# A change to a kernel

A Trainium2 kernel in raw Bass. Each change is traced through the code before it is run; then its result is given, and at the end why.

## The inputs

From the reference program:

~~~python
D_MODEL = 1024
BATCH = 1
SEQ = 512
DEPTH = 1
DEC_BATCH = 1
DEC_SEQ = 64
PAST_LEN = 512
CHUNK = 64
SSM_WIDTH = D_MODEL
SSM_GROUP = 16
SSM_GROUPS = SSM_WIDTH // SSM_GROUP
SSM_STATE = 64
N_HEADS = 16
HEAD_DIM = 64
N_KV_HEADS = 4
Q_PER_KV = N_HEADS // N_KV_HEADS
ATT_WIDTH = N_HEADS * HEAD_DIM
KV_WIDTH = N_KV_HEADS * HEAD_DIM
WINDOW = 128
WIN_CHUNKS = WINDOW // CHUNK
N_MEM = 256
X_HEADS = 4
X_HEAD_DIM = D_MODEL // X_HEADS
X_WIDTH = X_HEADS * X_HEAD_DIM
D_FF = 4 * D_MODEL
EPS = 1e-6
NEG_INF = -1e30
OFF_Q = SSM_WIDTH
OFF_K = OFF_Q + ATT_WIDTH
OFF_V = OFF_K + KV_WIDTH
OFF_GS = OFF_V + KV_WIDTH
OFF_GA = OFF_GS + D_MODEL
IN_WIDTH = OFF_GA + D_MODEL
kernel_name = "hybrid_s5_swa_streaming_step"
~~~

The reference program's inputs, by name, type and shape:

~~~text
x_prompt: float32 [1, 512, 1024]
x_sample: float32 [1, 64, 1024]
mem_prompt: float32 [1, 256, 1024]
cache_win_k: float32 [1, 1, 128, 4, 64]
cache_win_v: float32 [1, 1, 128, 4, 64]
state_ssm_re: float32 [1, 1, 64, 64]
state_ssm_im: float32 [1, 1, 64, 64]
cache_mem_k: float32 [1, 1, 256, 4, 256]
cache_mem_v: float32 [1, 1, 256, 4, 256]
norm_mix_pre: float32 [1, 1024]
norm_mix_post: float32 [1, 1024]
w_in: float32 [1, 1024, 4608]
ssm_a_re: float32 [1, 64, 64]
ssm_a_im: float32 [1, 64, 64]
ssm_log_dt: float32 [1, 64]
ssm_b_re: float32 [1, 64, 64, 16]
ssm_b_im: float32 [1, 64, 64, 16]
ssm_c_re: float32 [1, 64, 16, 64]
ssm_c_im: float32 [1, 64, 16, 64]
ssm_d: float32 [1, 1024]
w_glu: float32 [1, 1024, 1024]
attn_sinks: float32 [1, 16]
p_ssm: float32 [1, 1024, 1024]
p_att: float32 [1, 1024, 1024]
w_out: float32 [1, 1024, 1024]
norm_x_pre: float32 [1, 1024]
norm_x_post: float32 [1, 1024]
norm_mem: float32 [1, 1024]
w_xq: float32 [1, 1024, 1024]
w_xk: float32 [1, 1024, 1024]
w_xv: float32 [1, 1024, 1024]
w_xo: float32 [1, 1024, 1024]
norm_ff_pre: float32 [1, 1024]
norm_ff_post: float32 [1, 1024]
w_ff1: float32 [1, 1024, 4096]
w_ff2: float32 [1, 4096, 1024]
~~~

## The kernel

This version passes the check below. Parts that the changes do not touch are left out, as marked.

~~~python
import math
from contextlib import ExitStack
import concourse.bass as bass
from concourse import mybir
F32 = mybir.dt.float32
F32R = mybir.dt.float32r
I32 = mybir.dt.int32
ACT = mybir.ActivationFunctionType
ALU = mybir.AluOpType
AX = mybir.AxisListType
P = 128
D = 1024
KT = D // P
TP, TS = 512, 64
TT = TP + TS
HT = TT // 2
EPS = 1e-6
NMEM = 256
CH = 64
NKV, HD = 4, 64
KV = NKV * HD
# ... lines 22 to 31 left out
T_Z, T_PATT, T_GLU, T_PSSM, T_WOUT = 0, 36, 44, 52, 60
T_XK, T_XV, T_XQ, T_XO, T_FF = 68, 76, 84, 92, 100
QUARTERS = 4
T_END = T_FF + 16 * QUARTERS
AHEAD = 3
SSM_SLABS = {m: list(range(12 + 3 * m, 15 + 3 * m)) for m in range(8)}
# ... lines 38 to 40 left out
class Chain:
    def __init__(self, eng, sem):
        self.eng, self.sem, self.base, self.k, self.i, self.per = eng, sem, 0, 0, None, 0
    def __call__(self, ins):
        self.k += 1
        ins.then_inc(self.sem, 1)
        self.eng.wait_ge(self.sem, self.base + self.k + (0 if self.i is None else self.i * self.per))
# ... lines 48 to 54 left out
def build(nc, a):
    ds = bass.ds
    ctx = ExitStack()
    with ctx:
        def at(off, name, shape, dt=F32):
            with ExitStack() as s:
                if off:
                    s.enter_context(nc.sbuf_tensor(f"below_{name}", [P, off // 4], F32))
                return s.enter_context(nc.sbuf_tensor(name, shape, dt))
        X0 = 5120
# ... lines 65 to 93 left out
        aH = at(A0, "aH", [P, KT, TT], F32R)
        aL = at(A0 + KT * TT * 4, "aL", [P, KT, TT], F32R)
        wraw = [at(W0 + s * 4096, f"wraw{s}", [P, KT, P]) for s in range(2)] + [at(S0 + 32768, "wraw2", [P, KT, P])] + \
               [at(Z0 + 8 * TT * 4 + s * 4096, f"wraw{3 + s}", [P, KT, P]) for s in range(2)]
        wH = [at(W0 + (2 + s) * 4096, f"wH{s}", [P, KT, P], F32R) for s in range(4)]
        wL = [at(W0 + (6 + s) * 4096, f"wL{s}", [P, KT, P], F32R) for s in range(4)]
# ... lines 100 to 103 left out
        q4 = at(Q0, "q4", [P, 4, TT // CH, 2 * CH])
# ... lines 105 to 158 left out
        cv = nxt("cv", [P, KV])
# ... lines 160 to 163 left out
        fout = nxt("fout", [PAIRS, 4, P])
        pta = [nxt(f"pta{b}", [P, 8, P]) for b in range(2)]
        ptb = [nxt(f"ptb{b}", [P, 4, P]) for b in range(2)]
# ... lines 167 to 172 stand in the diff
        gsig = at(S0 + 36864 + 2 * TT * 4, "gsig", [P, 2, TT])
        mmH = at(K0, "mmH", [P, KT, NMEM], F32R)
        mmL = at(S0 + 36864, "mmL", [P, KT, NMEM], F32R)
        memr = [at(X0 + i * 4096, f"memr{i}", [P, D]) for i in range(2)]
        memn = [at(X0 + 8192 + i * 4096, f"memn{i}", [P, D]) for i in range(2)]
# ... lines 178 to 189 left out
        pt_at = ((X0, X0 + 4096), (X0 + 8192, X0 + 12288), (S0 + 32768, S0 + 36864))
# ... lines 191 to 198 left out
        xh = at(S0 + 46080, "xh", [P, D])
# ... lines 200 to 204 left out
        g4 = at(X0 + 4096, "g4", [P, D])
        gff = at(S0 + 36864, "gff", [P, D])
        comb = at(Q0 + 8192, "comb", [P, 4, 4 * P])
        s_at = (X0, X0 + 9216, Z0 + 34816)
        sumH = [at(o, f"sumH{i}", [P, 4, HT], F32R) for i, o in enumerate(s_at)]
        sumL = [at(o + 4608, f"sumL{i}", [P, 4, HT], F32R) for i, o in enumerate(s_at)]
        stmp = at(Z0 + 34816 + 4608, "stmp", [P, 4, HT])
        p_1 = at(N0 + 9216, "p_1", [P, HT])
        p_16 = at(N0 + 10368, "p_16", [P, HT])
        p_165 = at(S0 + 50176, "p_165", [P, HT])
        ndump = [at(X0 + 8192, "ndump0", [P, D]), at(X0 + 12288, "ndump1", [P, D])]
        half_s = [[at(X0 + 16384, "h00", [P, 512]), at(S0 + 50176, "h01", [P, 512])],
                  [at(N0, "h10", [P, 512]), at(N0 + 2048, "h11", [P, 512])]]
        dump = at(S0, "dump", [P, 10, 512])
        s1 = at(N0, "s1", [P, 4, 512])
        s1h = at(N0 + 8192, "s1h", [P, 512])
        gp = ctx.enter_context(nc.psum_tensor("gp", [P, 4, 512], F32))
# ... lines 222 to 229 stand in the diff
        def by_time(ap):
            return ap.rearrange("p (s c) -> p c s", s=SB)
        def sem(name):
            return ctx.enter_context(nc.semaphore(name))
# ... lines 234 to 245 left out
        mem_loaded = [sem(f"mem_loaded{s}") for s in range(2)]
# ... lines 247 to 252 left out
        wl_done = sem("wl_done")
        gemm_done = sem("gemm_done")
        evac_act = sem("evac_act")
        evac_dve = sem("evac_dve")
        in_h = sem("in_h")
        in_l = sem("in_l")
# ... lines 259 to 286 left out
        y_ps = sem("y_ps")
# ... lines 288 to 297 left out
        s_read = sem("s_read")
# ... lines 299 to 305 left out
        rden_ready = sem("rden_ready")
        rdenx_ready = sem("rdenx_ready")
        sc_cleared = sem("sc_cleared")
# ... lines 309 to 314 stand in the diff
        mmh_done = sem("mmh_done")
        mml_done = sem("mml_done")
        memr_used = sem("memr_used")
# ... lines 318 to 388 left out
        T_OUT = (T_WOUT, T_XO)
        TURN_BANK = (sp_[:, 2:4], sp_[:, 2:4], sp_[:, 2:4], gp[:, 0:2])
        MIX_BANK = (gp[:, 0:2], sp_[:, 2:4], sp_[:, 0:2], sp_[:, 2:4])
# ... lines 392 to 397 stand in the diff
        PAIR = {"g0": gp[:, 0:2], "g1": gp[:, 2:4], "s": sp_[:, 2:4]}
        def raw_slot(t):
            if t >= T_FF + 16 and (t - T_FF) % 16 < 8:
# ... lines 401 to 456 left out
        IN_X0, IN_ATT, IN_Y, IN_Y2, IN_MIX, IN_FF = (8 * n for n in range(6))
        N_RAW = 16
        ACT_BEFORE = {T_Z: 0, T_PATT: 36, T_GLU: 36, T_PSSM: 44, T_XK: 44, T_XQ: 52}
        DVE_BEFORE = {T_Z: 0, T_PATT: 0, T_GLU: 8, T_PSSM: 8, T_WOUT: 16, T_XK: 16, T_XQ: 16, T_XO: 24, T_FF: 24}
        block = ctx.enter_context(nc.Block())
        @block.sync
        def _(sp):
            def load_w(t, s, src):
                if not isinstance(t, int):
                    sp.wait_ge(wl_done, t - 1)
                elif t >= 2:
                    assert s == raw_slot(t)
                    sp.wait_ge(wl_done, slot_free(t))
# ... lines 470 to 501 left out
            for t0, name in ((T_PATT, "p_att"), (T_GLU, "w_glu"), (T_PSSM, "p_ssm"), (T_WOUT, "w_out"), (T_XK, "w_xk"),
                             (T_XV, "w_xv"), (T_XQ, "w_xq"), (T_XO, "w_xo")):
                for j in range(8):
                    if t0 in (T_WOUT, T_XK, T_XV, T_XO):
# ... lines 506 to 508 left out
                        else:
                            sp.wait_ge(wl_done, slot_free(t0 + j))
                        sp.dma_start(wraw[w][:].rearrange("p (k a) c -> p k (a c)", k=2),
                                     w_of[name][:, 2 * i:2 * i + 2, 512 * c:512 * c + 512]).then_inc(w_loaded[w], 16)
                    else:
                        load_w(t0 + j, j % 2, w_of[name][:, :, j * P:(j + 1) * P])
                    if t0 == T_PATT and j == 0:
                        sp.wait_ge(tab_ps, 8)
                        sp.dma_start(cv[:], a["cache_win_v"][0, 0].rearrange("w h d -> w (h d)")).then_inc(cache_loaded, 16)
                        sp.dma_start(ck[:], a["cache_win_k"][0, 0].rearrange("w h d -> w (h d)")).then_inc(cache_loaded, 16)
                    if t0 == T_PATT and j == 3:
# ... lines 520 to 527 left out
                    if t0 == T_PATT and j >= 3:
                        load_gate = j - 3
                        if load_gate == 0:
# ... lines 531 to 539 stand in the diff
                    if t0 == T_GLU and j < 7:
# ... lines 541 to 546 stand in the diff
                        sp.dma_start(gate[:, n % 2], gates[n - 8]).then_inc(gate_loaded[n % 2], 16)
                    if t0 == T_WOUT and j == 4:
                        sp.wait_ge(in_l, IN_MIX + KT)
                        for dst, vec, done in ((g1, "norm_mix_post", g1_loaded), (g2, "norm_x_pre", g2_loaded)):
                            sp.dma_start(dst[:], a[vec][0].partition_broadcast(P)).then_inc(done, 16)
                        sp.dma_start(xT[:], a["x_prompt"][0].rearrange("(u p) d -> p u d", p=P)).then_inc(res_loaded, 16)
                        sp.dma_start(xh[0:TS], a["x_sample"][0]).then_inc(res_loaded, 16)
                    if t0 == T_XO and j == 4:
                        sp.wait_ge(xo_ps, 4)
                        for dst, vec, done in ((g3, "norm_x_post", g3_loaded), (g4, "norm_ff_pre", g4_loaded),
                                                (gff, "norm_ff_post", gff_loaded)):
                            sp.dma_start(dst[:], a[vec][0].partition_broadcast(P)).then_inc(done, 16)
                    if t0 == T_XK and j == 4:
                        sp.wait_ge(gemm_done, T_XK)
                        sp.dma_start(smk[:], a["cache_mem_k"][0, 0].rearrange("(m p) h d -> p m (h d)", p=P)).then_inc(smk_loaded, 16)
                    if t0 == T_XQ and j == 5:
                        sp.wait_ge(xnr_ready, 5)
                        sp.dma_start(smv[:], a["cache_mem_v"][0, 0].rearrange("(m p) h d -> p m (h d)", p=P)).then_inc(smv_loaded, 16)
            for q in range(QUARTERS):
                for j in range(8):
# ... lines 567 to 572 left out
                    if p >= 2:
                        sp.wait_ge(wl_done, operand_at(q, p - 2, "RB1"))
                        sp.wait_ge(comb_ready, comb_at(q, p - 2, "T4"))
                    elif p == 0:
                        sp.wait_ge(wl_done, slot_free(t))
# ... lines 578 to 580 left out
                    else:
                        sp.wait_ge(wl_done, operand_at(q - 1, 3, "RB1"))
# ... lines 583 to 587 left out
                for j in range(8):
                    c, i = j // 4, j % 4
                    t = T_FF + 8 + 16 * q + j
                    if q and j < 2:
                        sp.wait_ge(wl_done, operand_at(q, 2, "RB1"))
                        sp.wait_ge(comb_ready, comb_at(q, 2, "T4"))
                    else:
                        sp.wait_ge(wl_done, slot_free(t))
                    if q == QUARTERS - 1 and j == 4:
                        sp.wait_ge(wl_done, operand_at(q, 3, "T4"))
# ... lines 598 to 611 left out
        def _(pool):
# ... lines 613 to 656 left out
            def out_table(m):
                if m >= 3:
                    pool.wait_ge(y_ps, m - 2)
# ... lines 660 to 685 left out
            pool.wait_ge(in_h, KT)
# ... lines 687 to 697 left out
            pool.wait_ge(gemm_done, T_PATT)
            for half in range(2):
                there = slice(64 - 64 * half, 128 - 64 * half)
                g.tensor_copy(kx[64 * half:64 * half + 64], z[there, 16:18, :]).then_inc(kx_ready, 1)
                pool.wait_ge(kx_ready, half + 1)
# ... lines 703 to 706 left out
            for half in range(2):
                there = slice(64 - 64 * half, 128 - 64 * half)
                g.tensor_copy(ksx[64 * half:64 * half + 64], ks[there]).then_inc(kx_ready, 1)
                pool.wait_ge(kx_ready, half + 3)
# ... lines 711 to 717 left out
            def combine(q, p):
                ra, rb = pair_raw(p)
                t = T_FF + 16 * q + 2 * p
                def free(name):
                    if p:
                        pool.wait_ge(wl_done, operand_at(q, p - 1, name))
                    elif q > 1:
                        pool.wait_ge(wl_done, operand_at(q - 1, 3, name))
# ... lines 726 to 758 left out
        def _(act):
            seq = Chain(act, act_seq)
            s_ = nc.scalar
            def split_h(t, j):
                s = j % 4
                if isinstance(t, int):
                    w = raw_slot(t)
                    act.wait_ge(w_loaded[w], 16 * raw_uses(t))
                else:
                    w = j % 2
                    act.wait_ge(w_loaded[w], 8 * (t - w) + 16)
                if not isinstance(t, int):
                    act.wait_ge(gemm_done, t - 3)
                elif t >= T_FF + 16 and 8 <= (t - T_FF) % 16 < 11:
                    act.wait_ge(gemm_done, product_at((t - T_FF) // 16, 3, ("RA1", "T3", "T3")[(t - T_FF) % 16 - 8]))
                elif t >= 4:
                    act.wait_ge(gemm_done, g_count(t - 3))
                s_.activation(wH[s][:], wraw[w][:], ACT.Copy).then_inc(wh_done, 1)
            def result(j):
                return gp[:, 2 * (j % 2):2 * (j % 2) + 2, 0:HT]
            def halves(ap):
                return ap.rearrange("p (h c) -> p h c", h=2)
# ... lines 781 to 791 left out
            def row_h(i):
                t0, n = tok[i]
# ... lines 794 to 796 left out
                last.then_inc(xh_done, 1) if i < 4 else last.then_inc(in_h, KT)
# ... lines 798 to 810 left out
            def cut_h(dst, src):
                n_raw[0] += 1
                act.wait_ge(raw_ready, n_raw[0])
                s_.activation(dst, src, ACT.Copy).then_inc(in_h, 1)
            def evac_z(t, j):
# ... lines 816 to 826 left out
                elif t < 8:
                    s_.activation(z[:, t, :].rearrange("p (s h c) -> p h c s", s=SB, h=2),
                                  result(j).rearrange("p h (c s) -> p h c s", s=SB), ACT.Copy).then_inc(evac_act, 1)
                else:
                    s_.activation(halves(z[:, t, :]), result(j), ACT.Copy).then_inc(evac_act, 1)
# ... lines 832 to 882 left out
            def xt_copy(m):
                act.wait_ge(tab_ps, m + 1)
                s_.activation(xt[:].rearrange("p c (a s) q -> p (c a) (s q)", a=2), sp_[:, :, 0:2 * P], ACT.Copy).then_inc(xtab_cp, 1)
                if m >= 2:
                    act.wait_ge(y_ps, m - 1)
                s_.activation(toep[m % 2][:].rearrange("p (b c) -> p b c", b=2), sp_[:, 0:2, T0:T0 + 64], ACT.Copy).then_inc(toep_cp, 1)
            def evac_gate(t, j, n):
# ... lines 890 to 892 left out
                s_.activation(halves(sq[:, j % 2]), result(j), ACT.Copy).then_inc(evac_act, 1)
# ... lines 894 to 938 left out
            def band_step(n, b, wide=True, c0=0):
                for h in range(2):
                    if wide:
                        act.wait_ge(pt_ps, 2 * n + h + 1)
                        s_.activation(pta[b][:, 4 * h:4 * h + 4, :],
                                      sp_[:, 0, :].rearrange("p (i c) -> p i c", i=4), ACT.Copy).then_inc(pta_cp, 1)
                    if c0 is not None:
                        soften(n + 1, 1 - b, c0, h)
                act.wait_ge(inv_ps, n + 1)
                if not isinstance(n, int) or n:
                    act.wait_ge(att_done, n)
                s_.activation(inv[:].rearrange("p r c -> p (r c)"), sp_[:, 3, :], ACT.Copy).then_inc(inv_cp, 1)
            for half in range(2):
                soften(0, 0, 128, half)
            act.wait_ge(va_ps, 7)
            s_.activation(fout[:].rearrange("p (b i) c -> p b (i c)", b=2), sp_[0:PAIRS, 0:2, 0:2 * P], ACT.Copy).then_inc(va_cp, 1)
            band_step(0, 0, wide=False, c0=64)
            band_step(1, 1)
# ... lines 957 to 976 stand in the diff
                    for k in range(KT):
                        s_.activation(z[:, k, :], z[:, k, :], ACT.Gelu_apprx_tanh).then_inc(gelu_done, 1)
                    act.wait_ge(gelu_done, 8)
                s_.activation(bH[:, j, :].rearrange("p (c s) -> p c s", s=SB), by_time(z[:, j, :]), ACT.Copy).then_inc(in_h, 1)
                if j:
                    gate_sig(j)
            for j in range(8):
                split_h(T_GLU + j + AHEAD, j + AHEAD)
                act.wait_ge(gemm_done, T_GLU + j + 1)
                s_.activation(halves(raw[:, j % 2]), result(j), ACT.Sigmoid).then_inc(evac_act, 1)
                cut_h(aH[:, j, :], sq[:, j % 2])
                if j in (1, 2):
                    gate_sig(7 + j)
            for j in range(8):
                split_h(T_PSSM + j + AHEAD, j + AHEAD)
# ... lines 992 to 994 left out
            def mem_norm(i):
                act.wait_ge(mem_loaded[i], 16)
# ... lines 997 to 1005 left out
            def square_out(g, c, u, n):
                act.wait_ge(*out_done(g, c, u))
                src = out_tile(g, c, u)
                done, i = ((ss0_ready, 0), (ss1_ready, 1))[c]
                s_.activation(ndump[g][0:src.shape[0], 0:512], src, ACT.Square, accum_out=stat(i, u)).then_inc(done, 1)
                act.wait_ge(done, 5 * g + n)
# ... lines 1012 to 1020 left out
            def rows_h(g, u, n):
                act.wait_ge(rows_ps, 5 * g + n)
                t0, rows = row_tokens(u)
# ... lines 1024 to 1052 left out
            def evac_mem(n):
                act.wait_ge(gemm_done, T_XK + 4 * n + 4)
                dst = mk if n < 2 else mv
                for m in range(2):
                    s_.activation(dst[:, m, 512 * (n % 2):512 * (n % 2) + 512], KV_BANK[n][m], ACT.Copy).then_inc(evac_act, 1)
# ... lines 1058 to 1168 left out
            def operand_h(q, p, name):
# ... lines 1170 to 1183 left out
                s_.activation(wH[i][:, k0:k1, :], operand_source(p, name), ACT.Copy).then_inc(wh_done, 1)
            def pair_square(q, p, e):
                j = 2 * p + e
                n = 8 * q + 2 * p + 2 - e
                act.wait_ge(evac_dve, DVE_BEFORE[T_FF] + n)
                r = raw[:, e] if e else raw[:, e, HT:TT]
                seq(s_.activation(r, r, ACT.Relu))
                act.wait_ge(in_l, IN_FF + n - 2)
# ... lines 1192 to 1195 left out
                s_.activation(fH[:, j, 0:TT], sq[:, e], ACT.Copy).then_inc(in_h, 1)
            def out_11(q, p):
                act.wait_ge(gemm_done, product_at(q, p, "RA1"))
                s_.activation(raw[:, 0, 0:HT], PAIR_BANK[p % 2][0], ACT.Relu).then_inc(out11_done, 1)
            def keep_p1(q, p):
                act.wait_ge(gemm_done, product_at(q, p, "RA0"))
                if p:
                    act.wait_ge(evac_dve, DVE_BEFORE[T_FF] + 8 * q + 2 * p - 1)
                s_.activation(p_1[:], PAIR_BANK[p % 2][0], ACT.Copy).then_inc(p1_ready, 1)
            def sum_h(i):
# ... lines 1206 to 1209 left out
                dst = bH[:, 0:4, HT:TT] if i == 1 else sumH[(0, 1, 0, 2)[i - 1]][:]
# ... lines 1211 to 1261 left out
        def _(dve):
            seq = Chain(dve, dve_seq)
            v = nc.vector
            def split_l(t, j):
                w, s = raw_slot(t) if isinstance(t, int) else j % 2, j % 4
                dve.wait_ge(wh_done, w_count(t + 1) if isinstance(t, int) else t + 1)
                v.tensor_tensor(wL[s][:], wraw[w][:], wH[s][:], ALU.subtract).then_inc(wl_done, 1)
            def result(j):
                return gp[:, 2 * (j % 2):2 * (j % 2) + 2, 0:HT]
            def halves(ap):
                return ap.rearrange("p (h c) -> p h c", h=2)
            n_in = [0]
            def cut_l(dst, src, h):
                n_in[0] += 1
                dve.wait_ge(in_h, n_in[0])
                v.tensor_tensor(dst, src, h, ALU.subtract).then_inc(in_l, 1)
# ... lines 1278 to 1297 left out
            def row_l(i):
                t0, n = tok[i]
                dve.wait_ge(xh_done, i + 1) if i < 4 else dve.wait_ge(in_h, KT)
# ... lines 1301 to 1304 left out
                last.then_inc(xl_done, 1) if i < 4 else last.then_inc(in_l, KT)
# ... lines 1306 to 1432 left out
            def y_out(m):
                dve.wait_ge(y_ps, m + 1)
                u = z[:, m, :].rearrange("p (s c) -> p s c", s=SB)
                v.scalar_tensor_tensor(u, u, gains[:, 8 * G_D + m:8 * G_D + m + 1], y_slot, ALU.mult, ALU.add).then_inc(y_evac, 1)
            def ssm_step(m):
                t0 = SSM_SLABS[m][0] + AHEAD
# ... lines 1439 to 1449 left out
            dve.wait_ge(gemm_done, T_PATT)
# ... lines 1451 to 1453 left out
            def score(n, b, c0, between=None):
# ... lines 1455 to 1465 left out
                for half in range(2):
                    if half and between:
                        between()
                    even, odd = (4 * half, 4 * half + 2), (4 * half + 1, 4 * half + 3)
                    for i in odd:
                        last = keys(i, 128, 192, 0, sink[:, i:i + 1], (mstat if c0 < 128 else mxw)[:, i:i + 1])
                    if c0 < 128:
                        seq(last)
                    for i in even:
                        last = keys(i, c0, 192, c0, sink[:, i:i + 1], mxw[:, i:i + 1])
                    if c0 < 128:
                        for i in odd:
                            last = keys(i, c0, 128, 64 + c0, mstat[:, i:i + 1], mxw[:, i:i + 1])
                last.then_inc(s_read, 1)
                dve.wait_ge(s_read, n + 1)
                v.tensor_tensor(esink[:, b, :], sink[:], mxw[:], ALU.subtract)
                v.tensor_scalar(negm[:, b, :], mxw[:], -1.0, None, ALU.mult).then_inc(m_ready, 1)
            def band_step(n, b):
                def copy_narrow():
                    dve.wait_ge(pt_ps, 2 * n + 2)
                    v.tensor_copy(ptb[b][:].rearrange("p r c -> p (r c)"), sp_[:, 1, :]).then_inc(ptb_cp, 1)
                dve.wait_ge(es_ready, n + 1)
                seq(v.tensor_tensor(den[:, b, :], den[:, b, :], esink[:, b, :], ALU.add))
                v.reciprocal(rden[:, b, :], den[:, b, :]).then_inc(rden_ready, 1)
                if n < 7:
                    score(n + 2, b, 0, copy_narrow)
                else:
                    copy_narrow()
                dve.wait_ge(inv_cp, n + 1)
                dve.wait_ge(o_ps, n + 1)
                v.tensor_tensor(q4[:, :, ds(n, 1), :].rearrange("p r o c -> p r (o c)"),
                                sp_[:, 2, :].rearrange("p (r c) -> p r c", r=4), inv[:], ALU.mult).then_inc(att_done, 1)
# ... lines 1498 to 1516 stand in the diff
                split_l(T_GLU + j + AHEAD, j + AHEAD)
                dve.wait_ge(evac_act, ACT_BEFORE[T_GLU] + j + 1)
                dve.wait_ge(in_l, n_in[0])
                v.tensor_tensor(sq[:, j % 2].rearrange(natural, s=SB), raw[:, j % 2].rearrange(natural, s=SB), by_time(z[:, j, :]),
                                ALU.mult).then_inc(raw_ready, 1)
                cut_l(aL[:, j, :], sq[:, j % 2], aH[:, j, :])
            for j in range(8):
                split_l(T_PSSM + j + AHEAD, j + AHEAD)
                dve.wait_ge(gsig_ready, 8 + j + 1)
                dve.wait_ge(gemm_done, T_PSSM + j + 1)
                v.tensor_tensor(halves(sq[:, j % 2]), result(j), halves(gsig[:, j % 2]), ALU.mult).then_inc(evac_dve, 1)
                dve.wait_ge(evac_dve, 8 + j + 1)
                dve.wait_ge(in_l, n_in[0])
                v.tensor_tensor(raw[:, j % 2], sq[:, j % 2], m1[:, j, :], ALU.add).then_inc(raw_ready, 1)
                n_in[0] += 1
                dve.wait_ge(in_h, n_in[0])
                v.tensor_tensor(uH[:, j, TT:TT + TS], raw[:, j % 2, TP:TT], uH[:, j, TP:TT], ALU.subtract)
                v.tensor_tensor(uL[:, j, :], raw[:, j % 2, 0:TP], uH[:, j, 0:TP], ALU.subtract).then_inc(in_l, 1)
            def mem_scale(i):
                dve.wait_ge(mn_ready, i + 1)
                seq(v.reciprocal(memss[:, 4 + i:5 + i], memss[:, 2 + i:3 + i]))
                v.tensor_scalar(memn[i][:], memr[i][:], memss[:, 4 + i:5 + i], None, ALU.mult).then_inc(memr_used, 1)
# ... lines 1539 to 1568 left out
            def rows_l(g, u, n):
                dve.wait_ge(bh_done, 5 * g + n)
                t0, rows = row_tokens(u)
                yH, yL = ((aH, aL), (bH, bL))[g]
                v.tensor_tensor(yL[:, :, t0:t0 + rows].rearrange("p (b k) q -> p b k q", b=2),
                                ROW_BANKS[g][u].rearrange("p b (k q) -> p b k q", k=4)[:, :, :, 0:rows],
                                yH[:, :, t0:t0 + rows].rearrange("p (b k) q -> p b k q", b=2), ALU.subtract).then_inc(bl_done, 1)
# ... lines 1576 to 1644 left out
            for j in range(8):
# ... lines 1646 to 1654 left out
                v.tensor_copy(halves(xq[:, j, :]), result(j)).then_inc(evac_dve, 1)
# ... lines 1656 to 1709 left out
            def evac_unit(q, c, n):
# ... lines 1711 to 1715 left out
                dst = s_tile(u) if q == 3 and c == 1 else o_tile(u, c)
                if q == 0:
                    v.tensor_copy(dst, FF2_BANK[c][u]).then_inc(ff2_evac, 1)
                else:
                    v.tensor_tensor(dst, o_tile(u, c), FF2_BANK[c][u], ALU.add).then_inc(ff2_evac, 1)
# ... lines 1721 to 1733 left out
            def operand_l(q, p, name):
                dve.wait_ge(wh_done, operand_at(q, p, name))
                i, k0, k1 = operand_place(p, name)
                v.tensor_tensor(wL[i][:, k0:k1, :], operand_source(p, name), wH[i][:, k0:k1, :], ALU.subtract).then_inc(wl_done, 1)
            def pair_low(q, p, e):
                j = 2 * p + e
                dve.wait_ge(in_h, n_in[0] + 8 * q + 2 * p + 2 - e)
                v.tensor_tensor(fH[:, j, TT:TT + TS], sq[:, e, TP:TT], fH[:, j, TP:TT], ALU.subtract)
                v.tensor_tensor(fL[:, j, :], sq[:, e, 0:TP], fH[:, j, 0:TP], ALU.subtract).then_inc(in_l, 1)
# ... lines 1743 to 1855 left out
        def _(pe):
            mm = nc.tensor.matmul
            tr = nc.tensor.transpose
            def gemm(t, j, xh, xl, free, ready=None, cols=((0, HT), (HT, HT)), middle=None):
                pe.wait_ge(wl_done, t + 1)
                if free is not None:
                    pe.wait_ge(*free)
                s, b = j % 4, 2 * (j % 2)
                for k in range(KT):
                    if middle and k == KT // 2:
                        middle()
                    if ready is not None:
                        pe.wait_ge(in_l, ready + k + 1)
                    for w, y in ((wH[s], xh), (wH[s], xl), (wL[s], xh)):
                        for h, (c0, n) in enumerate(cols):
                            last = mm(gp[:, b + h, 0:n], w[:, k, :], y[:, k, c0:c0 + n],
                                      start=(k == 0 and w is wH[s] and y is xh),
                                      stop=(k == KT - 1 and w is wL[s]))
                last.then_inc(gemm_done, 1)
            def first_slabs(h):
                for t in range(2):
                    c0, n = ((0, 256), (256, 320))[h]
                    if h == 0 and t == 0:
                        for done, w, y in (((wh_done, 1), wH[0], aH), ((xl_done, 2), wH[0], aL), ((wl_done, 1), wL[0], aH)):
                            pe.wait_ge(*done)
# ... lines 1881 to 1887 left out
                    if h == 0:
                        pe.wait_ge(wl_done, t + 1)
# ... lines 1890 to 1897 left out
            def turn_rows(i):
                t0, n = tok[i]
# ... lines 1900 to 1917 left out
            pe.wait_ge(in_l, IN_X0 + KT)
            first_slabs(1)
            def z_slab(t, j, ready=None):
                free = (evac_act, 2 if t == 2 else t - 1)
# ... lines 1922 to 1978 left out
            def outputs(m):
# ... lines 1980 to 1996 left out
                last.then_inc(y_ps, 1)
# ... lines 1998 to 2003 left out
            def band_scores(n, b, c0, keys):
                pe.wait_ge(kx_ready, 4 if n == 8 else 2)
                if n >= 1:
                    pe.wait_ge(s_read, n)
# ... lines 2008 to 2032 left out
            pe.wait_ge(evac_act, T_PATT)
# ... lines 2034 to 2054 left out
            def spread_inverse(n, b):
                pe.wait_ge(rdenx_ready, n + 1)
                if n >= 1:
                    pe.wait_ge(att_done, n)
                for kv in range(4):
                    last = tr(sp_[:, 3, kv * P:(kv + 1) * P], rdenx[:, 2 * kv:2 * kv + 2, :].rearrange("p a d -> p (a d)"), ident[:])
                last.then_inc(inv_ps, 1)
# ... lines 2062 to 2068 stand in the diff
                if n >= 1:
                    pe.wait_ge(ptb_cp, n)
                for h in range(2):
                    if h and scores:
                        if n == 0:
                            keep_turning(4)
                        scores()
                    if wide and (n > 1 or h):
                        pe.wait_ge(pta_cp, 2 * n - 2 + h)
                    for kv in (2 * h, 2 * h + 1):
                        for par in range(2):
                            if wide:
                                q = 2 * (kv % 2) + par
                                last = tr(sp_[:, 0, q * P:(q + 1) * P], sc[b][:, 2 * kv + par, 64 * par:64 * par + P], ident[:])
                    for kv in (2 * h, 2 * h + 1):
                        both = sc[b][:, 2 * kv:2 * kv + 2, :].rearrange("p a c -> p (a c)")
# ... lines 2085 to 2090 stand in the diff
                    else:
                        pe.wait_ge(ptb_cp, n + 1)
                    for kv in range(4):
                        c = slice(kv * HD, (kv + 1) * HD)
                        for par in range(2):
                            dst = sp_[64 * par:64 * par + 64, 2, kv * P:(kv + 1) * P]
                            st = dict(start=(kv == 0 and (piece == "wide" or not wide)),
                                      stop=(kv == 3 and piece == "narrow"), skip_group_check=True)
                            if piece == "wide":
                                last = mm(dst, v_wide(c), pta[b][:, 2 * kv + par, :], tile_position=(0, 64 * par), **st)
                            else:
                                r = slice(64 * par, 64 * par + 64)
                                last = mm(dst, v_narrow(c, par), ptb[b][r, kv, :], tile_position=(64 * par, 64 * par), **st)
                last.then_inc(o_ps, 1)
            def v_pair(n):
                return lambda c: vp[:, n, c]
            def v_one(n):
                return lambda c, par: vp[64:128, n - 1 if n else 8, c] if par else vp[0:64, n, c]
# ... lines 2109 to 2115 left out
            band_step(0, 0, False, None, v_one(0), lambda: band_scores(2, 0, 0, k_keys(2, 0)))
            band_step(1, 1, True, v_pair(8), v_one(1), lambda: band_scores(3, 1, 0, k_keys(3, 0)))
            for n in range(2, 6):
# ... lines 2119 to 2143 stand in the diff
            for j in range(8):
                free = (evac_act, ACT_BEFORE[T_PSSM] + j - 1) if j < 2 else (evac_dve, 8 + j - 1)
                gemm(T_PSSM + j, j, aH, aL, free, IN_Y2 if j == 0 else None)
# ... lines 2147 to 2153 left out
            def by_token(dst, s, k, kk, u, yH=fH, yL=fL):
                if u == "h":
                    passes = [(yH[:, k, TP:TT + TS], w) for w in (wH[s], wL[s])]
                else:
                    c0 = slice(u * P, (u + 1) * P)
                    passes = [(yH[:, k, c0], wH[s]), (yH[:, k, c0], wL[s]), (yL[:, k, c0], wH[s])]
# ... lines 2160 to 2163 left out
            def fold_half(g, c):
# ... lines 2165 to 2169 left out
                mm(FOLD_BANK[g][c], fold[:, 0:TS], half_s[g][c][:], start=True, stop=True).then_inc(fold_ps, 1)
# ... lines 2171 to 2183 left out
            for i in range(4):
                pe.wait_ge(wl_done, T_WOUT + i + 1)
                for kk, u in [(kk, u) for kk in range(2) for u in ("h", 0, 3, 1, 2)] if i < 3 else [(kk, u) for u in UNITS for kk in range(2)]:
                    k = 2 * i + kk
                    if u == "h":
                        pe.wait_ge(in_l, IN_MIX + k + 1)
                    if k == 0 and u in ("h", 1):
                        pe.wait_ge(evac_dve, 15 if u == "h" else 16)
# ... lines 2192 to 2198 left out
            for i in range(2):
                pe.wait_ge(wl_done, T_WOUT + 4 + i + 1)
# ... lines 2201 to 2209 left out
            pe.wait_ge(wl_done, T_WOUT + 8)
# ... lines 2211 to 2229 left out
            for j in range(16):
                n, i = j // 4, j % 4
                pe.wait_ge(wl_done, T_XK + j + 1)
# ... lines 2233 to 2261 left out
            def head_scores(h):
                pe.wait_ge(evac_dve, DVE_BEFORE[T_XQ] + 2 * h + 2)
# ... lines 2264 to 2322 left out
            for j in range(8):
                free = (evac_act, ACT_BEFORE[T_XQ] + 2 * (j - 1)) if j < 2 else (evac_dve, DVE_BEFORE[T_XQ] + j - 1)
# ... lines 2325 to 2332 left out
            pe.wait_ge(evac_dve, DVE_BEFORE[T_XQ] + 7)
# ... lines 2334 to 2343 left out
            for i in range(4):
                pe.wait_ge(wl_done, T_XO + i + 1)
# ... lines 2346 to 2353 left out
            for i in range(2):
                pe.wait_ge(wl_done, T_XO + 4 + i + 1)
# ... lines 2356 to 2366 left out
            pe.wait_ge(wl_done, T_XO + 8)
# ... lines 2368 to 2376 left out
            def first_ff1(j, h):
                c0, n = ((0, 256), (256, 320))[h]
# ... lines 2379 to 2427 left out
            def pair_products(q, p):
                lower = slice(0, HT)
                upper = slice(HT, TT)
# ... lines 2431 to 2538 left out
~~~

## The check

Each version is built for the chip and then run in the instruction-level simulator with its race detector on. The run must end, and the outputs must be finite and agree with the reference within bounds. A version can fail by a data race, a semaphore race, a deadlock, NaN or inf, wrong values, a read of memory that it has not written, or a refusal by the build. The simulator fills memory that was never written with NaN and refuses most reads of bytes that still belong to an earlier tile. The race detector takes semaphore waits and drains, with what follows from them, as order. Queue order serves between TensorE's matmuls and transposes, except in the row-tile case below; on another engine it does not order a compute instruction's write after an earlier compute instruction's read, whatever the distance. It also counts as data races, when nothing orders them, two engines on one PSUM bank and 32-partition quadrant, reads included; two matmuls from different row tiles of one tiling mode into one bank and quadrant; and two Pool instructions in which different Q7 cores both read or both write the same 16 partitions, the cores being counted from each operand's start partition. A wait on an engine's compute instruction covers its earlier compute instructions. Most reads of SBUF or PSUM bytes last written under another tensor's name are refused, padding included.

## Change 1, to the kernel above

~~~diff
--- before.py
+++ after.py
@@ -167,6 +167,8 @@
         rdenx = nxt("rdenx", [P, 8, HD])
         cidi = at(S0, "cidi", [P, NB], I32)
         m1 = at(Q0, "m1", [P, KT, TT])
+        eH = at(X0, "eH", [P, KT, 4 * CH], F32R)
+        eL = at(X0 + 8192, "eL", [P, KT, 4 * CH], F32R)
         bH = at(S0, "bH", [P, KT, TT], F32R)
         bL = at(S0 + KT * TT * 4, "bL", [P, KT, TT], F32R)
         gate = at(S0 + 36864, "gate", [P, 2, TT])
@@ -222,8 +224,14 @@
         sp_ = ctx.enter_context(nc.psum_tensor("sp", [P, 4, 512], F32))
         gates = nc.dram_tensor("gates_scratch", (16, P, TT), F32).ap()
         x2_away = nc.dram_tensor("x2_scratch", (P, 4, D), F32).ap()
-        def att_slab(k):
-            return q4[:, k // 2, :, (k % 2) * CH:(k % 2 + 1) * CH]
+        def late_slab(k):
+            return q4[:, k // 2, 4:9, (k % 2) * CH:(k % 2 + 1) * CH]
+        def early_slabs(half):
+            return q4[:, :, 0:4, half * CH:half * CH + CH]
+        def early(tile, half):
+            return tile[:].rearrange("p (r h) (n q) -> p h r n q", h=2, q=CH)[:, half]
+        def late(tile, k):
+            return tile[:, k, 4 * CH:].rearrange("p (n q) -> p n q", q=CH)
         Y0, T0 = 2 * NB, 3 * NB
         v_slot = [sp_[:, :, c * NB:(c + 1) * NB] for c in range(2)]
         y_slot = sp_[:, :, Y0:Y0 + NB]
@@ -309,6 +317,8 @@
         inv_ps = sem("inv_ps")
         inv_cp = sem("inv_cp")
         att_done = sem("att_done")
+        eh_ready = sem("eh_ready")
+        el_ready = sem("el_ready")
         gsig_ready = sem("gsig_ready")
         mn_ready = sem("mn_ready")
         mm_ps = sem("mm_ps")
@@ -392,6 +402,8 @@
         KV_BANK = [[gp[:, 2 * (n % 2) + m, :] for m in range(2)] for n in range(4)]
         FIRST = (gp[:, 0], gp[:, 2], gp[:, 3], gp[:, 1])
         SECOND = (sp_[:, 2], sp_[:, 3], sp_[:, 0], sp_[:, 1])
+        PATT_BANK = [(gp[:, j, 0:256], sp_[:, j, 0:320]) for j in range(4)] + \
+                    [(gp[:, 2 * (j % 2), 0:256], gp[:, 2 * (j % 2) + 1, 0:320]) for j in range(4)]
         ROW_BANKS = ({0: sp_[:, 0:2], 1: sp_[:, 0:2], "h": sp_[:, 2:4], 2: sp_[:, 0:2], 3: sp_[:, 2:4]},
                      {0: sp_[:, 0:2], 1: sp_[:, 2:4], "h": sp_[:, 0:2], 2: sp_[:, 2:4], 3: sp_[:, 0:2]})
         FF1_PAIR = [[None, None, None, None, "g1", "g0", "s", "g1"]] + [["s", "g0", "g1", "s", "g0", "g1", "s", "g1"]] * 3
@@ -531,9 +543,6 @@
                             for s in range(2):
                                 sp.wait_ge(gate_stored[s], 16 * 8)
                             sp.wait_ge(att_done, 9)
-                            sp.wait_ge(y_ps, 8)
-                            for i in range(2):
-                                sp.dma_start(memr[i][:], a["mem_prompt"][0, i * P:(i + 1) * P, :]).then_inc(mem_loaded[i], 16)
                         if load_gate >= 2:
                             sp.wait_ge(gsig_ready, load_gate - 1)
                         sp.dma_start(gate[:, load_gate % 2], gates[8 + load_gate]).then_inc(gate_loaded[load_gate % 2], 16)
@@ -541,6 +550,10 @@
                         n = 5 + j
                         sp.wait_ge(gsig_ready, n - 1)
                         sp.dma_start(gate[:, n % 2], gates[8 + n if n < 8 else n - 8]).then_inc(gate_loaded[n % 2], 16)
+                    if t0 == T_GLU and j == 5:
+                        sp.wait_ge(gemm_done, T_GLU)
+                        for i in range(2):
+                            sp.dma_start(memr[i][:], a["mem_prompt"][0, i * P:(i + 1) * P, :]).then_inc(mem_loaded[i], 16)
                     if (t0 == T_PSSM and j >= 6) or (t0 == T_WOUT and j < 2):
                         n = (6 + j if t0 == T_PSSM else 14 + j)
                         sp.wait_ge(gsig_ready, n - 1)
@@ -957,20 +970,28 @@
             with act.Fori(1, 3) as i:
                 for b in range(2):
                     band_step(2 * i + b, b)
+            def early_h(half):
+                act.wait_ge(att_done, 4)
+                act.wait_ge(y_ps, 8)
+                s_.activation(early(eH, half), early_slabs(half), ACT.Copy).then_inc(eh_ready, 1)
+            early_h(0)
             band_step(6, 0)
+            early_h(1)
             band_step(7, 1)
+            split_h(T_PATT + AHEAD, AHEAD)
             band_step(8, 0, c0=None)
             act.wait_ge(att_done, 9)
             act.wait_ge(state_stored, 16 * 8)
             for k in range(KT):
-                s_.activation(aH[:, k, :].rearrange("p (n q) -> p n q", q=CH), att_slab(k), ACT.Copy).then_inc(in_h, 1)
+                s_.activation(late(aH, k), late_slab(k), ACT.Copy).then_inc(in_h, 1)
             def gate_sig(n):
                 act.wait_ge(gate_loaded[n % 2], 16 * (n // 2 + 1))
                 if n >= 2:
                     act.wait_ge(evac_dve, n - 1)
                 s_.activation(gsig[:, n % 2], gate[:, n % 2], ACT.Sigmoid).then_inc(gsig_ready, 1)
             for j in range(8):
-                split_h(T_PATT + j + AHEAD, j + AHEAD)
+                if j:
+                    split_h(T_PATT + j + AHEAD, j + AHEAD)
                 if j == 0:
                     gate_sig(0)
                     act.wait_ge(y_evac, 9)
@@ -1498,19 +1519,29 @@
             score(0, 0, 128)
             y_out(7)
             score(1, 1, 64)
+            def early_l(half):
+                dve.wait_ge(eh_ready, half + 1)
+                v.tensor_tensor(early(eL, half), early_slabs(half), early(eH, half), ALU.subtract).then_inc(el_ready, 1)
             for n in range(9):
                 band_step(n, n % 2)
+                if n in (6, 7):
+                    early_l(n - 6)
+                if n == 7:
+                    split_l(T_PATT + AHEAD, AHEAD)
             dve.wait_ge(state_stored, 16 * 8)
             for k in range(KT):
-                cut_l(aL[:, k, :].rearrange("p (n q) -> p n q", q=CH), att_slab(k), aH[:, k, :].rearrange("p (n q) -> p n q", q=CH))
+                cut_l(late(aL, k), late_slab(k), late(aH, k))
             for j in range(8):
-                split_l(T_PATT + j + AHEAD, j + AHEAD)
+                if j:
+                    split_l(T_PATT + j + AHEAD, j + AHEAD)
                 natural = "p (c s) -> p c s"
                 if j:
                     cut_l(bL[:, j, :].rearrange(natural, s=SB), by_time(z[:, j, :]), bH[:, j, :].rearrange(natural, s=SB))
                 dve.wait_ge(gsig_ready, j + 1)
                 dve.wait_ge(gemm_done, T_PATT + j + 1)
-                v.tensor_tensor(halves(m1[:, j, :]), result(j), halves(gsig[:, j % 2]), ALU.mult).then_inc(evac_dve, 1)
+                lower, upper = PATT_BANK[j]
+                v.tensor_tensor(m1[:, j, 0:256], lower, gsig[:, j % 2, 0:256], ALU.mult)
+                v.tensor_tensor(m1[:, j, 256:TT], upper, gsig[:, j % 2, 256:TT], ALU.mult).then_inc(evac_dve, 1)
                 if j == 0:
                     cut_l(bL[:, j, :].rearrange(natural, s=SB), by_time(z[:, j, :]), bH[:, j, :].rearrange(natural, s=SB))
             for j in range(8):
@@ -2062,7 +2093,25 @@
             def keep_turning(count):
                 for i in range(count):
                     mm(sp_[:, 3, 0:P], ones[:], ones[:], start=True, stop=True)
-            def band_step(n, b, wide, v_wide, v_narrow, scores):
+            def patt_half(j, h):
+                t = T_PATT + j
+                c0, dst = ((0, PATT_BANK[j][0]), (256, PATT_BANK[j][1]))[h]
+                xh, xl = ((eH, eL), (aH[:, :, 256:TT], aL[:, :, 256:TT]))[h]
+                pe.wait_ge(wl_done, t + 1)
+                pe.wait_ge(s_read, 9)
+                for done, group in ((eh_ready if h == 0 else in_h, ((wH[j % 4], xh), (wL[j % 4], xh))),
+                                    (el_ready if h == 0 else in_l, ((wH[j % 4], xl),))):
+                    if j == 0 and h == 0:
+                        pe.wait_ge(done, 2)
+                    for k in range(KT):
+                        if j == 0 and h == 1:
+                            pe.wait_ge(done, IN_ATT + k + 1)
+                        for w, y in group:
+                            last = mm(dst, w[:, k, :], y[:, k, :], start=(k == 0 and w is wH[j % 4] and y is xh),
+                                      stop=(k == KT - 1 and y is xl))
+                if h:
+                    last.then_inc(gemm_done, 1)
+            def band_step(n, b, wide, v_wide, v_narrow, scores, meanwhile=None):
                 if n == 0:
                     keep_turning(3)
                 pe.wait_ge(p_ready, n + 1)
@@ -2085,6 +2134,8 @@
                         last = tr(sp_[:, 1, kv * P:(kv + 1) * P], both[:, P:2 * P], ident[:])
                     last.then_inc(pt_ps, 1)
                 spread_inverse(n, b)
+                if meanwhile:
+                    meanwhile()
                 for piece in (("wide",) if wide else ()) + ("narrow",):
                     if piece == "wide":
                         pe.wait_ge(pta_cp, 2 * n)
@@ -2119,25 +2170,16 @@
                 band_step(n, n % 2, True, v_pair(n - 2), v_one(n),
                           lambda: band_scores(n + 2, n % 2, 0, k_keys(n + 2, 0)))
             band_step(6, 0, True, v_pair(4), v_one(6), lambda: band_scores(8, 0, 0, sample_keys))
-            band_step(7, 1, True, v_pair(5), v_one(7), None)
-            band_step(8, 0, True, lambda c: cv[:, c], v_one(8), None)
-            def gemm_high_first(t, xh, xl, free, ready):
-                pe.wait_ge(wl_done, t + 1)
-                pe.wait_ge(*free)
-                for done, group in ((in_h, ((wH[0], xh), (wL[0], xh))), (in_l, ((wH[0], xl),))):
-                    for k in range(KT):
-                        pe.wait_ge(done, ready + k + 1)
-                        for w, y in group:
-                            for h in range(2):
-                                last = mm(gp[:, h, 0:HT], w[:, k, :], y[:, k, h * HT:(h + 1) * HT],
-                                          start=(k == 0 and done is in_h and w is wH[0]), stop=(k == KT - 1 and done is in_l))
-                last.then_inc(gemm_done, 1)
-            for j in range(8):
-                free = (s_read, 9) if j < 2 else (evac_dve, j - 1)
-                if j == 0:
-                    gemm_high_first(T_PATT, aH, aL, free, IN_ATT)
-                else:
-                    gemm(T_PATT + j, j, aH, aL, free)
+            band_step(7, 1, True, v_pair(5), v_one(7), None, lambda: patt_half(0, 0))
+            band_step(8, 0, True, lambda c: cv[:, c], v_one(8), None, lambda: patt_half(1, 0))
+            patt_half(2, 0)
+            patt_half(3, 0)
+            for j in range(4):
+                patt_half(j, 1)
+            for j in range(4, 8):
+                pe.wait_ge(evac_dve, {4: 2, 5: 4, 6: 5, 7: 6}[j])
+                for h in range(2):
+                    patt_half(j, h)
             for j in range(8):
                 free = (evac_dve, 8 + j - 1) if j < 2 else (evac_act, ACT_BEFORE[T_GLU] + j - 1)
                 gemm(T_GLU + j, j, bH, bL, free, IN_Y if j == 0 else None)
~~~

### Trace

1. Hunks in the diff's order.
- Tiles: `eH` at X0 and `eL` at X0+8192, each [P, 8, 256] F32R, 8192 bytes per partition.
- Views: `att_slab` becomes `late_slab`, `early_slabs`, `early` and `late`, over `q4`, `eH`/`eL` and `aH`/`aL`.
- Semaphores: `eh_ready`, `el_ready`.
- `PATT_BANK`: for j 0..3, gp bank j and sp bank j; for j 4..7, pairs of gp banks.
- Sync: the `memr` loads move from T_PATT to T_GLU j == 5, behind `gemm_done` 44.
- Activation queue: `early_h(0)` and `early_h(1)` stand before bands 6 and 7; `split_h(39)` is moved forward; late slabs only are cut afterwards.
- Vector queue: `early_l(0)` and `early_l(1)` follow bands 6 and 7; `split_l(39)` is moved forward; the m1 product is split in two.
- TensorE: `patt_half` and a `meanwhile` hook in `band_step`; a new order for the T_PATT products.

2. Shapes. `early(eH, half)` splits 8 slabs as r=4, h=2 and 256 columns as n=4, q=64, giving [P, 4, 4, 64]. `early_slabs(half)` is `q4[:, :, 0:4, half*64:half*64+64]`, also [P, 4, 4, 64]. Slab k = 2r+half maps to q4's r = k//2, as the old `att_slab` did. `late` has 576−256 = 320 columns, n=5, and matches `4:9`. Both operands are SBUF, and the shapes agree.

3. PSUM sizes. 256 and 320 fp32 columns are 1024 and 1280 bytes, inside a 2 KiB bank. The halves of one j use different banks, so no first-matmul clear touches the sibling half. The `start` test uses identity of `w` and `y`; the tuple holds the same `xh` object, so exactly one start and one stop occur per half.

4. Do the later slabs overwrite an unread bank? j=4 uses gp 0 and 1 and waits for `evac_dve` 2, after m1 slabs 0 and 1. j=5 uses gp 2 and 3 and waits for 4. j=6 waits for 5, which is slab 4's reader; j=7 waits for 6, slab 5's. T_GLU j=0 waits for 7 and j=1 for 8, covering slabs 6 and 7. The increment rides on the second m1 product and covers the first. These close.

5. `pe.wait_ge(s_read, 9)` guards gp against score reads. The ninth `s_read` comes from score(8), called in the Vector band_step(6). It needs `band_scores(8, ...)`, issued in TensorE's band_step(6). Both precede the first `patt_half`, so this wait can be met. `wl_done` 37 is tile 36's split, made in the z phase with AHEAD = 3, so it is also available.

6. Data for the early halves. Columns 0..255 are bands 0..3; `early_h` waits for `att_done` 4, whose fourth increment is the Vector write of n=3. It also waits for `y_ps` 8 before writing X0. Which other tiles below X0+16384 are live in bands 6 to 8 is in left-out lines; no verdict is drawn from them.

7. Can `patt_half(0, 0)` proceed in its place? In TensorE's order, band_step(7) does transposes with `pt_ps`, then `spread_inverse(7, 1)`, then `meanwhile()` = `patt_half(0, 0)`, and only then the wide and narrow pieces, ending in `last.then_inc(o_ps, 1)`. Bands 0..6 have left `o_ps` at 7. Inside `patt_half` with j=0, h=0 the loop's first trip executes `pe.wait_ge(eh_ready, 2)` and the second `pe.wait_ge(el_ready, 2)`.

8. `eh_ready` 2. The Activation queue runs `early_h(0)`, band_step(6), `early_h(1)`. Its band_step(6) needs `pt_ps` 13 and 14, the scores for band 7, `inv_ps` 7 and `att_done` 6. TensorE's bands up to 6 supply the transposes and inverse, and the Vector band 5 supplies the sixth `att_done`. Therefore `early_h(1)` can issue without TensorE's band 7 output, and the first trip's 16 matmuls can run.

9. `el_ready` 2. Only `early_l` increments this new semaphore, and every use of it is in the diff. The Vector loop is `for n in range(9): band_step(n, n % 2)`, followed by `if n in (6, 7): early_l(n - 6)`. By hand: after n=6, `early_l(0)` gives `el_ready` 1; after n=7, `early_l(1)` gives 2. The second increment thus stands behind the whole Vector band_step(7).

10. What does the Vector band_step(7) wait for? `es_ready` 8, then `copy_narrow()` with `pt_ps` 16, then `inv_cp` 8, then `dve.wait_ge(o_ps, n + 1)` = 8. The first ones are reachable: TensorE issued band 7's transposes and inverse before the hook. `o_ps` 8 is not: it is the increment at the end of TensorE's band_step(7), after the hook.

11. The cycle is therefore:
- TensorE in band 7 waits for `el_ready` 2 before its output pieces.
- `el_ready` 2 needs `early_l(1)`, queued behind the Vector `o_ps` 8 wait.
- `o_ps` 8 needs TensorE's pieces of band 7.

Could another increment of `o_ps` break it? The printed protocol pairs one increment per band with a wait of n+1 before reading sp bank 2. An extra one would let the Vector engine read that bank before its matmuls, which the passing version's race check excludes. Could TensorE pass the wait by reordering? The Trainium skill's TensorE page allows only weight loads to be pulled ahead and keeps matmuls in program order; a semaphore wait stands in the stream here anyway.

12. Remaining queues. Activation reaches band_step(8) and stops at `att_done` 8, since the Vector multiply of band 7 never runs. Sync stops at `att_done` 9. Neither can raise `el_ready`. The moved `split_h(39)`, `split_l(39)` pair keeps its order in `wh_done` and `wl_done`; `split_l(39)` is also behind the stuck band, but it is not needed by slab 0.

13. The moved `memr` load overwrites eH only after `gemm_done` 44, and every reader of eH and eL is a T_PATT product counted by then. That access would be ordered had the run reached it.

14. Ranking. The three-part cycle of step 11 depends on queue order and fixed counts, so it is met on every schedule. A race on the unseen tiles under X0 is only possible and nothing printed shows it. Operand shapes and banks give no sign of a build refusal. The forecast is that the run stops in band 7 with TensorE at `el_ready` 1 of 2 and the Vector engine at `o_ps` 7 of 8.

Verdict before the run: it deadlocks (chance of passing: 3 in 100).

### Result

The version deadlocked.

~~~text
DeadlockException: Deadlock detected!
simulate(): machine quiescent with 48 timeline(s) still parked — deadlock:
  core 0 I-140: parked on SemWait { wait: SyncWait { sync_type: semaphore, id: 188, ant_name: Some("att_done"), wait_mode: sem_ge_imm, wait_value: Some(9), wait_reg: None }, receive_overhead_ns: 0 }
  core 0 I-1665: parked on SemWait { wait: SyncWait { sync_type: semaphore, id: 179, ant_name: Some("pt_ps"), wait_mode: sem_ge_imm, wait_value: Some(17), wait_reg: None }, receive_overhead_ns: 8 }
  core 0 I-3684: parked on SemWait { wait: SyncWait { sync_type: semaphore, id: 182, ant_name: Some("o_ps"), wait_mode: sem_ge_imm, wait_value: Some(8), wait_reg: None }, receive_overhead_ns: 7 }
[cut]
~~~

## Trying a fix

Step 11 found this fault: the message parks I-3684 at `o_ps` 8; I-140 (`att_done` 9) and I-1665 (`pt_ps` 17) fit its consequences, and the list is cut. `early_l(1)` must precede Vector band 7. Moving both calls one band earlier keeps `patt_half(0, 0)` in its place.

~~~diff
--- before.py
+++ after.py
@@ -1525,6 +1525,6 @@
             for n in range(9):
                 band_step(n, n % 2)
-                if n in (6, 7):
-                    early_l(n - 6)
+                if n in (5, 6):
+                    early_l(n - 5)
                 if n == 7:
                     split_l(T_PATT + AHEAD, AHEAD)
~~~

`early_h(1)` needs only Activation band 6, so `el_ready` 2 is reachable before Vector band 7, and TensorE can go on to raise `o_ps` 8. `split_l(39)` stays after band 7, where slab 3 still finds it in time. Counts are unchanged. The risk is a fault hidden so far: tiles in left-out lines that share X0 with `eH` and `eL`, or the moved `memr` loads. A pass is more likely than not. Chance of passing: 77 in 100.

The patched version passed the check.

The run confirms the reordered Vector work ends and passes; the patched version was not run on a chip. The patch cures the wait cycle and keeps the early products. "`early_l(1)` must precede Vector band 7" is too strong: a place inside that band before its `o_ps` wait would serve. In the patched order `score(8)` queues behind `early_l(0)`, and band 7's `reciprocal` behind `early_l(1)`.

## Why change 1 failed

The deciding rule comes from the code: a wait in an engine's stream holds back the instructions behind it, so two increments that each stand behind the other's wait never come. Before the change all T_PATT products followed TensorE's `band_step(8)`, so no band output waited for a cut of `q4`. A chip run (not run) would hang too; the Trainium skill's page on debugging hangs names unsatisfiable semaphore waits as a cause.

The trace in hindsight. The forecast before the first run was right and for the right cause. Steps 7, 9, 10 and 11 decided it, and they hold.

Step 12 is false in "Activation reaches band_step(8) and stops at `att_done` 8". The Activation `band_step(8, 0, c0=None)` is wide and first executes `act.wait_ge(pt_ps, 2 * n + h + 1)`, which is 17. TensorE has given two increments per band through band 7, so 16. The message shows a wait for `pt_ps` 17.

Step 13 is false in "every reader of eH and eL is a T_PATT product": `early_l` on the Vector engine also reads `eH`. Its conclusion stands, because `patt_half(0, 0)` waits for `el_ready` 2 before the products that `gemm_done` 44 counts are complete.

Step 6 left the X0 tiles to unprinted lines. The patched version keeps those placements and passes, which settles that doubt for the simulator only.

To carry over. When work is inserted in the middle of one engine's step, find the instruction that gives each semaphore it waits for, and check that no earlier wait on that producer's queue needs an increment the first engine issues only after the inserted work.
